# A change to a kernel

A Trainium2 kernel in raw Bass. Each change is traced through the code before it is run; then its result is given, and at the end why.

## The inputs

From the reference program:

~~~python
D_MODEL = 1024
BATCH = 1
SEQ = 1024
DEPTH = 2
EPS = 1e-6
D_ATT = D_MODEL // 2
D_HY = D_MODEL - D_ATT
ATT_HEADS = 4
ATT_V_DIM = D_ATT // ATT_HEADS
ATT_QK_DIM = ATT_V_DIM // 2
ROPE_DIM = ATT_QK_DIM // 4
ROPE_THETA = 500000.0
Q_BLOCK = 128
HY_SHORT_CONV = 3
HY_EMB_BANDS = 16
HY_EMB_DIM = 1 + 2 * HY_EMB_BANDS
HY_FILTER_FF = 64
HY_TARGET = 1e-2
HY_FAST_DECAY = 0.3
HY_SLOW_DECAY = 1.5
HY_MIN_DECAY = math.log(HY_TARGET) / HY_SLOW_DECAY
HY_MAX_DECAY = math.log(HY_TARGET) / HY_FAST_DECAY
IN_EVEN = 3 * D_ATT + 3 * D_HY
ML_HEADS = 4
ML_V_DIM = D_MODEL // ML_HEADS
ML_QK_DIM = ML_V_DIM // 2
ML_CHUNK = 128
SHORT_CONV = 3
ML_QK_W = 2 * ML_HEADS * ML_QK_DIM
IN_ODD = ML_QK_W + 2 * D_MODEL + 4 * ML_HEADS
N_GROUPS = 4
EXPERTS_PER_GROUP = 8
N_EXPERTS = N_GROUPS * EXPERTS_PER_GROUP
TOP_K = 2
D_EXPERT = D_MODEL // 2
MOE_BLOCK = 128
N_EVEN = (DEPTH + 1) // 2
N_ODD = DEPTH // 2
kernel_name = 'hybrid_diffattn_hyena_mlstm_hmoe_encoder'
~~~

The reference program's inputs, by name, type and shape:

~~~text
x: float32 [1, 1024, 1024]
mix_norm: float32 [2, 1024]
ffn_norm: float32 [2, 1024]
ev_w_in: float32 [1, 1024, 3072]
ev_q_norm: float32 [1, 64]
ev_k_norm: float32 [1, 64]
ev_lam_q1: float32 [1, 64]
ev_lam_k1: float32 [1, 64]
ev_lam_q2: float32 [1, 64]
ev_lam_k2: float32 [1, 64]
ev_subln: float32 [1, 128]
ev_hy_conv_w: float32 [1, 3, 1536]
ev_hy_conv_b: float32 [1, 1536]
ev_hy_f_w1: float32 [1, 33, 64]
ev_hy_f_b1: float32 [1, 64]
ev_hy_f_freq: float32 [1, 64]
ev_hy_f_w2: float32 [1, 64, 64]
ev_hy_f_b2: float32 [1, 64]
ev_hy_f_w3: float32 [1, 64, 1024]
ev_hy_skip: float32 [1, 512]
ev_w_out: float32 [1, 1024, 1024]
od_w_in: float32 [1, 1024, 3088]
od_conv_w: float32 [1, 3, 1024]
od_conv_b: float32 [1, 1024]
od_gate_b: float32 [1, 16]
od_out_norm: float32 [1, 1024]
od_w_out: float32 [1, 1024, 1024]
moe_wg: float32 [2, 1024, 4]
moe_bg: float32 [2, 4]
moe_we: float32 [2, 1024, 32]
moe_be: float32 [2, 32]
moe_w1: float32 [2, 32, 1024, 512]
moe_w3: float32 [2, 32, 1024, 512]
moe_w2: float32 [2, 32, 512, 1024]
~~~

## The kernel

This version passes the check below. Parts that the changes do not touch are left out, as marked.

~~~python
from contextlib import ExitStack
import numpy as np
import concourse.bass as bass
from concourse import mybir
F32 = mybir.dt.float32
F32R = mybir.dt.float32r
I32 = mybir.dt.int32
ALU = mybir.AluOpType
ACT = mybir.ActivationFunctionType
AX = mybir.AxisListType.X
P = 128
D = 1024
T = 1024
NT = T // P
KD = D // P
HALF = 512
EPS = 1e-6
AH = 4
DK = 64
# ... lines 20 to 22 left out
HC = 512 // P
FF = 64
EMB = 33
NF = 4
MH = 4
MV = 256
MVA = MV + 1
GROWS = 36
NEG = -1e30
KSCALE = 128 ** -0.5
NG = 4
EG = 8
NE = NG * EG
# ... lines 36 to 38 left out
NBLKP = 48
EMPTY = 2048
RING = 3
S_ATT, S_HY, S_OUT0, S_MOE0 = 0, 3, 6, 8
# ... lines 43 to 52 left out
def build(nc, I, out):
    ctx = ExitStack()
    with ctx:
# ... lines 56 to 68 left out
        def take(n):
            assert n <= POOL, n
            return pool[:n]
# ... lines 72 to 79 left out
        def sb(stack, name, shape, dt=F32, side=None):
            return stack.enter_context(nc.sbuf_tensor(name, shape, dt, side=side))
# ... lines 82 to 84 left out
        def sb_pair(stack, name, shape):
            at = -(-nc.sbuf_base // 32) * 32
            t = sb(stack, name, shape)
            return t, nc.alloc_sbuf_tensor_at(name + "_rest", shape, F32R, offset=at)
        ring, ring_rest = sb_pair(ctx, "ring", [P, RING, 4096])
# ... lines 90 to 95 left out
        xnT, xnL = sb_pair(ctx, "xnT", [P, KD, T])
        psum = ctx.enter_context(nc.psum_tensor("psum", [P, 8, 512], F32))
# ... lines 98 to 124 left out
        def load_chunk(sp, n):
            src = chunk_src(n)
            sp.dma_start(chunk_dst(n % RING, src), src).then_inc(chunk_in[n % RING], 16)
            issued[n % RING] = n // RING + 1
        def refill(sp, first, last, done, each):
            for n in range(first, last):
                if n + RING < S_END:
                    sp.wait_ge(done, each * (n - first + 1))
                    load_chunk(sp, n + RING)
# ... lines 134 to 139 left out
        def rest_of(out, whole, high):
            return nc.vector.tensor_tensor(out, whole, high.bitcast(F32), ALU.subtract)
        def split_product(dst, lhs, rhs, start, stop):
            nc.tensor.matmul(dst, lhs[0], rhs[0], start=start, stop=False)
            nc.tensor.matmul(dst, lhs[0], rhs[1], start=False, stop=False)
            return nc.tensor.matmul(dst, lhs[1], rhs[0], start=False, stop=stop)
        @phase
        def first_norm(src, gain):
            (gain_in, squared, mean_ok, root_ok, recip_ok, xn_ok, tr_lo, tr_hi, copied_lo, copied_hi) = take(10)
            x_in = pool[10:10 + NT // 2]
            with ExitStack() as st:
# ... lines 151 to 157 left out
                rows = src.rearrange("(j p) d -> p j d", p=P)
# ... lines 159 to 394 left out
        def attention(q, kH, kL, v, o):
            (scored, max_neg, expd, comb, turned_lo, turned_hi, wt_lo, wt_hi, summed, o_copied, lam_in, lam_ok,
             chain, q_high, q_rest) = take(15)
            with ExitStack() as st:
# ... lines 399 to 411 left out
                def pair(u):
                    b = 2 * (u % 3)
                    return psum[:, b:b + 2, :].rearrange("p a b -> p (a b)")
                with nc.Block() as block:
# ... lines 416 to 420 left out
                    def _(pe):
                        def scores(i, half):
# ... lines 423 to 429 left out
                            for n, (qs, ks) in enumerate(products):
                                for c in range(2):
                                    rows = slice(c * DK, (c + 1) * DK)
# ... lines 433 to 558 left out
        def out_route(name, yT, hs, head_gain, s0, xsrc, xdst, layer, slots, slot_gate, ctrl, xg):
# ... lines 560 to 565 left out
            with ExitStack() as st:
# ... lines 567 to 590 left out
                at = [0]
# ... lines 592 to 607 left out
                se = t("se", [P, 2, NT, EG])
# ... lines 609 to 613 left out
                both = t("both", [P, NT + 1, NE], F32R)
# ... lines 615 to 629 left out
                whole = plain[:].rearrange("p c k n -> p (c k n)")[:, 16 * (P + 3 * NBLKP):]
# ... lines 631 to 638 left out
                rows = xsrc.rearrange("(j p) d -> p j d", p=P)
                dst = xdst.rearrange("(j p) d -> p j d", p=P)
# ... lines 641 to 656 left out
                with nc.Block() as block:
# ... lines 658 to 735 left out
                    def _(pe):
                        def turn_y(j, half):
# ... lines 738 to 744 left out
                            for k in range(4):
                                at = (4 * half + k) * P
# ... lines 747 to 771 left out
                        def logits(j):
# ... lines 773 to 776 left out
                            at = j * (NG + NE)
# ... lines 778 to 811 left out
                    def _(act):
# ... lines 813 to 825 left out
                        def h_squares(j):
# ... lines 827 to 830 left out
                            for h in range(MH):
                                ins = nc.scalar.activation(h_sq[:, head(h)], hs[:, j, head(h)], ACT.Square,
# ... lines 833 to 839 left out
                        def move(j):
# ... lines 841 to 843 left out
                            nc.scalar.copy(xt[:, j % 2, 0:4, :], bank4(XT)).then_inc(copied_lo, 1)
# ... lines 845 to 869 left out
                        nc.scalar.copy(upperR[:], upper[:]).then_inc(ready, 1)
                        nc.scalar.copy(onesR[:], ones[:]).then_inc(ready, 1)
                        for j in range(NT):
# ... lines 873 to 879 left out
                            act.wait_ge(added, 2 * j + 2)
# ... lines 881 to 893 left out
                    def _(dve):
                        V = nc.vector
                        did = Tally(chain)
                        def step(ins):
                            dve.wait_ge(chain, did(ins))
# ... lines 899 to 915 left out
                        def h_scale(j):
# ... lines 917 to 922 left out
                            for h in range(MH):
                                ins = V.scalar_tensor_tensor(out=hs[:, j, head(h)], in0=hs[:, j, head(h)],
                                                             scalar=h_rs[:, j, h:h + 1], in1=h_bc[:, head(h)],
                                                             op0=ALU.mult, op1=ALU.mult)
                            ins.then_inc(h_scaled, 1)
# ... lines 928 to 932 left out
                        def add(j, c):
                            dve.wait_ge(proj, 2 * j + c + 1)
                            if c == 0:
                                dve.wait_ge(x_in[j % 3], 16 * (j // 3 + 1))
                            V.tensor_tensor(xr[:, j % 3, cols(c)], xr[:, j % 3, cols(c)], psum[:, 2 * (j % 2) + c, :],
                                            ALU.add).then_inc(added, 1)
# ... lines 939 to 1019 left out
                        V.tensor_tensor(ex[:, :, NG:NG + 1], mm[:, 1, :].unsqueeze(2), mm[:, 0, :].unsqueeze(2),
                                        ALU.subtract).then_inc(shifted, 1)
# ... lines 1022 to 1085 left out
        def hyena_project(z, yT, xnH, o, gain, post, hidden, consts):
# ... lines 1087 to 1089 left out
            with ExitStack() as st:
# ... lines 1091 to 1094 left out
                acc = sb(st, "conv_acc", [P, 2, T])
# ... lines 1096 to 1103 left out
                STEPS = 3 * HC
# ... lines 1105 to 1110 left out
                def piece(u):
                    return slice((u % 2) * 512, (u % 2 + 1) * 512)
                def head(h):
                    return slice(h * DV, (h + 1) * DV)
                def block_of(w, i):
                    c, ct = divmod(i, HC)
                    return w(S_HY + c)[:, :, ct * P:(ct + 1) * P]
                def x_piece(n):
                    half, quad = divmod(n, 2)
                    return (slice(None), slice(4 * quad, 4 * quad + 4), slice(half * 512, (half + 1) * 512))
                with nc.Block() as block:
                    @block.sync
                    def _(sp):
                        sp.dma_start(g_bc[:], gain.partition_broadcast(P)).then_inc(gain_in, 16)
                        sp.dma_start(cw[:], I["hy_conv_w"]).then_inc(weights_in, 16)
                        sp.dma_start(cb[:], I["hy_conv_b"]).then_inc(weights_in, 16)
                        for t, src in ((zp, I["c_positions"]), (w1, I["hy_w1"]), (w2, I["hy_w2"]), (fb, I["hy_fb"]),
# ... lines 1128 to 1134 stand in the diff
                            pe.wait_ge(scaled, j + 1)
                            if j >= 2:
                                pe.wait_ge(copied, j - 1)
                            for k in range(AH):
                                last = nc.tensor.transpose(psum[:, TURN + j % 2, k * P:(k + 1) * P],
                                                           o[:, j, k * P:(k + 1) * P], ident[:])
                            last.then_inc(turned, 1)
                        def hidden_layer(u):
                            if u == 0:
                                pe.wait_ge(mlp_in, 16 * 7)
                            if u < 2:
                                pe.wait_ge(copied, NT - 1 + u)
# ... lines 1147 to 1152 left out
                        for i in range(STEPS):
# ... lines 1154 to 1156 left out
                            for half in range(2):
                                ts = slice(half * 512, (half + 1) * 512)
                                for k in range(KD):
                                    if i == 0 and k % 4 == 0:
                                        pe.wait_ge(x_rest, 2 * half + k // 4 + 1)
# ... lines 1162 to 1164 left out
                            last.then_inc(proj, 1)
# ... lines 1166 to 1170 left out
                    def _(act):
# ... lines 1172 to 1174 left out
                        def squares(j):
                            if j >= 2:
                                act.wait_ge(squared, j - 1)
                            for h in range(AH):
                                ins = nc.scalar.activation(sq[:, j % 2, head(h)], o[:, j, head(h)], ACT.Square,
                                                           accum_out=ss[:, j, h:h + 1])
                            ins.then_inc(squared, 1)
# ... lines 1182 to 1184 left out
                        def move(j):
                            act.wait_ge(turned, j + 1)
                            nc.scalar.copy(yT[:, 0:4, j * P:(j + 1) * P],
                                           psum[:, TURN + j % 2, :].rearrange("p (k t) -> p k t", k=4)
                                           ).then_inc(copied, 1)
                        def split_w(i):
                            if i < STEPS:
                                if i % HC == 0:
                                    chunk_wait(act, S_HY + i // HC)
                                if i >= 2:
                                    act.wait_ge(proj, i - 1)
                                nc.scalar.copy(wH[:, i % 2, :, :], block_of(wide, i)).then_inc(w_high, 1)
                        split_w(0)
                        for n in range(4):
                            nc.scalar.copy(xnH[x_piece(n)], xnT[x_piece(n)]).then_inc(x_high, 1)
# ... lines 1200 to 1203 left out
                        for i in range(STEPS):
                            act.wait_ge(proj, i + 1)
# ... lines 1206 to 1217 left out
                            if i == MLP - 2:
                                act.wait_ge(squared, NT)
                                act.dma_start(w3b, I["hy_w3"][1]).then_inc(back_in, 16)
# ... lines 1221 to 1223 left out
                    def _(dve):
# ... lines 1225 to 1239 left out
                        def both_directions():
                            dve.wait_ge(mlp_in, 16 * 7)
                            dve.wait_ge(back_in, 16)
                            for s, op in ((0, ALU.add), (1, ALU.subtract)):
                                rows = slice(s * FF, (s + 1) * FF)
                                nc.vector.tensor_tensor(w3[rows, :], w3[rows, :], w3b[rows, :], op).then_inc(summed, 1)
# ... lines 1246 to 1249 left out
                        def scale(j):
                            dve.wait_ge(root_ok, j + 1)
                            dve.wait_ge(chain, did(nc.vector.reciprocal(rs[:, j, :], sd[:, j, :])))
                            for h in range(AH):
                                ins = nc.vector.scalar_tensor_tensor(out=o[:, j, head(h)], in0=o[:, j, head(h)],
                                                                     scalar=rs[:, j, h:h + 1], in1=g_bc[:, head(h)],
                                                                     op0=ALU.mult, op1=ALU.mult)
                            ins.then_inc(scaled, 1)
# ... lines 1258 to 1263 left out
                        for n in range(4):
                            dve.wait_ge(x_high, n + 1)
                            rest_of(xnL[x_piece(n)], xnT[x_piece(n)], xnH[x_piece(n)]).then_inc(x_rest, 1)
# ... lines 1267 to 1275 left out
                        for i in range(STEPS):
# ... lines 1277 to 1289 left out
                            dst = (z[:, ct, :], a, yT[:, 4 + ct, :])[c]
# ... lines 1291 to 1306 left out
        def hyena_filter(z, zT, hidden, consts, hs, hd, hinv):
# ... lines 1308 to 1311 left out
            with ExitStack() as st:
# ... lines 1313 to 1318 left out
                with nc.Block() as block:
                    @block.tensor
                    def _(pe):
                        def filters(n):
                            par, mt = divmod(n, NF)
                            t0 = par + 2 * mt * P
                            if n >= 2:
                                pe.wait_ge(mixed, 2 * n - 2)
                            for s in range(2):
                                rows = slice(s * FF, (s + 1) * FF)
# ... lines 1329 to 1331 left out
                        def turn(n):
                            par, mt = divmod(n, NF)
# ... lines 1334 to 1352 left out
                    def _(act):
                        def decay(n):
                            if n >= 2:
                                act.wait_ge(mixed, 2 * n - 2)
# ... lines 1357 to 1359 left out
                        for n in range(NT):
                            if n + 1 < NT:
                                decay(n + 1)
                            act.wait_ge(mixed, 2 * n + 2)
# ... lines 1364 to 1367 left out
                            if n == 0:
                                act.wait_ge(sized, 1)
                                nc.scalar.activation(total[0:1, :], hs[0:1, 0, :], ACT.Abs).then_inc(patched, 1)
                            if n % 2 == 0:
                                act.wait_ge(turned, n + 1)
                                nc.scalar.copy(zT[:, n, :], psum[:, 4, :]).then_inc(moved[0], 1)
# ... lines 1374 to 1382 left out
                    def _(dve):
# ... lines 1384 to 1389 left out
                        for n in range(NT):
# ... lines 1391 to 1393 left out
                            nc.vector.tensor_tensor(hs[:, n, :], psum[:, 2 * b, :], dec[:, b, :], ALU.mult
                                                    ).then_inc(mixed, 1)
                            nc.vector.tensor_tensor(hd[:, n, :], psum[:, 2 * b + 1, :], dec[:, b, :], ALU.mult
                                                    ).then_inc(mixed, 1)
                            if n:
                                larger(n - 1)
                            if n % 2:
                                dve.wait_ge(turned, n + 1)
                                nc.vector.tensor_copy(zT[:, n, :], psum[:, 5, :]).then_inc(moved[1], 1)
                        larger(NT - 1)
                        dve.wait_ge(normed, 1)
                        nc.vector.tensor_scalar(row[:], psum[0:1, SUM, :], EPS, None, ALU.add).then_inc(row_ok, 1)
                        dve.wait_ge(normed, 2)
# ... lines 1407 to 1424 stand in the diff
                def order_of(n, what):
                    return 2 * n + what + (n >= 3)
                MID = 6
                RESULTS = 2 * PIECES + 1
                SUMMED = PIECES - 3
                with nc.Block() as block:
                    @block.sync
                    def _(sp):
                        def load_inverse(kt):
                            sp.dma_start(inverse_table(kt), I["c_idft"][:, :, kt, :].rearrange("s p m -> p s m")
                                         ).then_inc(inv_in[kt], 16)
                        for n in range(PIECES):
# ... lines 1437 to 1443 stand in the diff
                        sp.wait_ge(done, order_of(SUMMED, 1) + 1)
                        for kt in range(2):
                            load_inverse(kt)
# ... lines 1447 to 1468 stand in the diff
                                                    inverse_table(kt)[:, s, :], start=(kt == 0 and s < 2),
                                                    stop=(kt == NF - 1 and s >= 2))
                        pe.wait_ge(copied, RESULTS)
                        for kt in range(NF):
                            pe.wait_ge(mixed, kt + 1)
                            pe.wait_ge(inv_in[kt], 16)
                            if kt < NF - 1:
                                for s in range(4):
                                    for ct in range(HC):
                                        inverse((s % 2) * HC + ct, s, kt)
                            else:
                                for i in range(2 * HC):
                                    inverse(i, i // HC, kt)
                                    inverse(i, 2 + i // HC, kt).then_inc(back, 1)
                    @block.scalar
                    def _(act):
# ... lines 1485 to 1493 stand in the diff
                            if n == 2:
                                keep(MID, mid, slice(0, 1))
                                act.wait_ge(skip_in, 16)
                            if 3 <= n < 3 + HC:
                                nc.scalar.activation(z[:, n - 3, :], z[:, n - 3, :], ACT.Copy, scale=skip[:, n - 3:n - 2]
                                                     ).then_inc(skipped, 1)
# ... lines 1500 to 1505 stand in the diff
                            [(0, 2, 1), (1, 3, 1), (2, 0, 1), (3, 1, 1)],
                            [(0, 3, 1), (1, 2, 1), (2, 1, 1), (3, 0, 1)],
                        ]
                        for kt in range(NF):
                            dve.wait_ge(copied, order_of(4 * kt + 3, 1) + 1)
                            if kt:
                                dve.wait_ge(mixed, kt)
# ... lines 1513 to 1546 stand in the diff
                            y = acc[:, i % 2, :]
                            dve.wait_ge(back, i + 1)
                            nc.vector.scalar_tensor_tensor(out=y, in0=psum[:, i, :],
                                                           scalar=hinv[:, ct:ct + 1], in1=z[:, ct, par:T:2],
                                                           op0=ALU.mult, op1=ALU.add).then_inc(added, 1)
                            dve.wait_ge(added, i + 1)
                            g = yT[:, 4 + ct, par:T:2]
                            did(nc.vector.tensor_tensor(g, g, y, ALU.mult))
                end_phase()
        @phase
        def experts(layer, slots, slot_gate, total, xg):
            (idx_ok, x_lo, x_hi, xh_ok, xl_ok, w_high, w_rest, w_used, silu_ok, hid_ok, h_turned, hh_ok, hl_ok,
             y_moved, met, yidx_ok) = take(16)
# ... lines 1560 to 1562 left out
            with ExitStack() as st:
# ... lines 1564 to 1583 left out
                def first(e):
# ... lines 1585 to 1591 left out
                def half_of(w, b, e, c, half):
                    at = c if first(e) else b + c + 1
# ... lines 1594 to 1601 left out
                with nc.Block() as block:
# ... lines 1603 to 1665 left out
                    def _(pe):
                        def product(banks, xh, xl, b, e, c, half, ks):
# ... lines 1668 to 1678 left out
                            for o, bank in enumerate(banks):
                                cols = slice(512 * o, 512 * o + 512)
                                for n, k in enumerate(ks):
                                    ins = nc.tensor.matmul(psum[:, bank, :], xh[:, k, :], w3[1][:, n, cols],
                                                           start=False, stop=(half == 1 and n == len(ks) - 1))
                            ins.then_inc(w_used, 1)
# ... lines 1685 to 1694 left out
                        def turn_hid(e):
                            pe.wait_ge(hid_ok, e + 1)
                            for k in range(4):
                                ins = nc.tensor.transpose(psum[:, 4, k * P:(k + 1) * P],
                                                          hid[:, k * P:(k + 1) * P], ident[:])
                            ins.then_inc(h_turned, 1)
# ... lines 1701 to 1738 left out
                    def _(act):
                        def split(b, e, c, half):
# ... lines 1741 to 1745 left out
                            nc.scalar.copy(half_of(wH, b, e, c, half), raw(e, c, half)).then_inc(w_high, 1)
                        def move_x(e):
                            for half, turned in ((0, x_lo), (1, x_hi)):
                                act.wait_ge(turned, e + 1)
                                nc.scalar.copy(xgH[:, 4 * half:4 * half + 4, :], quarter(half)).then_inc(xh_ok, 1)
# ... lines 1751 to 1761 left out
                        def move_hid(e):
                            act.wait_ge(h_turned, e + 1)
                            nc.scalar.copy(hidH[:], quarter(4)).then_inc(hh_ok, 1)
# ... lines 1765 to 1787 left out
                    def _(dve):
                        def rest(out, whole, high):
                            return nc.vector.tensor_tensor(out, whole, high.bitcast(F32), ALU.subtract)
# ... lines 1791 to 1794 left out
                        def move_x(e):
                            for half in range(2):
                                dve.wait_ge(xh_ok, 2 * e + half + 1)
                                ks = slice(4 * half, 4 * half + 4)
                                ins = rest(xgL[:, ks, :], quarter(half), xgH[:, ks, :])
                            ins.then_inc(xl_ok, 1)
# ... lines 1801 to 1806 left out
                        def move_hid(e):
                            dve.wait_ge(hh_ok, e + 1)
                            rest(hidL[:], quarter(4), hidH[:]).then_inc(hl_ok, 1)
# ... lines 1810 to 1834 left out
        def overflow(layer, slots, slot_gate, ctrl, total):
# ... lines 1836 to 1840 left out
            with ExitStack() as st:
# ... lines 1842 to 1859 left out
                with nc.Block() as block:
# ... lines 1861 to 1889 left out
                    def _(pe):
                        def one(i):
                            pe.wait_ge(got, 16 * (i + 1))
                            for k in range(KD):
                                ins = nc.tensor.transpose(psum[:, k // 4, (k % 4) * P:(k % 4 + 1) * P],
# ... lines 1895 to 1898 left out
                            for c in range(2):
                                wc = w[:, c, :].rearrange("p (k c) -> p k c", k=8)
                                pe.wait_ge(w_in[c], 16 * (i + 1))
                                for k in range(KD):
                                    ins = nc.tensor.matmul(psum[:, 2 + c, :], xgT[:, k, :], wc[:, k, :],
# ... lines 1904 to 1906 left out
                            for k in range(4):
                                ins = nc.tensor.transpose(psum[:, 4, k * P:(k + 1) * P], hid[:, k * P:(k + 1) * P],
# ... lines 1909 to 1913 left out
                            for half in range(2):
                                for k in range(4):
                                    ins = nc.tensor.matmul(psum[:, 5 + half, :], hidT[:, k, :],
# ... lines 1917 to 1946 left out
        def renorm(src, gain):
            (gain_in, squared, mean_ok, root_ok, recip_ok, xn_ok, tr_lo, tr_hi, copied_lo, copied_hi) = take(10)
            x_in = pool[10:10 + NT]
            with ExitStack() as st:
# ... lines 1951 to 1955 left out
                rows = src.rearrange("(j p) d -> p j d", p=P)
# ... lines 1957 to 2038 left out
        def ml_project_qk(qkT, G, xnH):
            (proj, padded, convolved, silued, weights_in, edges, evac, chain, x_high, x_rest, w_high, w_rest,
             gate_high, gate_rest) = take(14)
            with ExitStack() as st:
                up = sb(st, "ml_u_padded", [P, 2, T + 2])
                acc = sb(st, "ml_conv_acc", [P, 2, T])
# ... lines 2045 to 2155 left out
        def ml_project_vo(vA, xnH):
            (proj, evac, staged0, staged1, edges, w_high, w_rest, w_used) = take(8)
            staged = (staged0, staged1)
            with ExitStack() as st:
                so = sb(st, "ml_sigmoid_o", [P, 2, HALF])
# ... lines 2161 to 2228 left out
        def ml_gates(G, cols, colb, apr, qkT, kn):
            (bias_in, rows_ok, shifted, sized, expd, logd, ready, powered, turned, moved, flipped, diag_ok,
             chain, k_turned, k_moved) = take(15)
            with ExitStack() as st:
# ... lines 2233 to 2241 left out
                with nc.Block() as block:
                    @block.sync
                    def _(sp):
                        sp.dma_start(gb[:], I["ml_gate_b"]).then_inc(bias_in, 16)
                    @block.tensor
                    def _(pe):
                        for gate in range(2):
                            for c in range(NT):
                                dst = psum[0:GROWS, 2 * gate + c // 4, (c % 4) * P:(c % 4 + 1) * P]
# ... lines 2251 to 2279 left out
                    def _(act):
# ... lines 2281 to 2286 left out
                        for j in range(NT):
                            act.wait_ge(k_turned, j + 1)
                            nc.scalar.copy(kn[:, j, :], psum[:, 4 + j % 2, :]).then_inc(k_moved, 1)
# ... lines 2290 to 2295 left out
                    def _(dve):
                        V = nc.vector
                        did = Tally(chain)
                        def step(ins):
                            dve.wait_ge(chain, did(ins))
# ... lines 2301 to 2348 left out
        def ml_scan(qkT, kn, vA, cols, colb, apr, hs):
            (s_ok, qc_ok, v_ok, cc_ok, e_ok, w_ok, scw_ok, t_ok, num_ok, h_ok, c_ok, kw_ok, den_ok,
             chain, recip_ok) = take(15)
            with ExitStack() as st:
# ... lines 2353 to 2370 left out
                with nc.Block() as block:
# ... lines 2372 to 2440 left out
                    def _(dve):
# ... lines 2442 to 2458 left out
                        def finish(u):
# ... lines 2460 to 2487 left out
                            if c >= NT // 2:
                                dst = hs[:, n, h * MV:(h + 1) * MV]
                                dve.wait_ge(recip_ok, u + 1)
                                first = (NT - 1 - c) * 2 * MH + (1 - d) * MH + h
                                dve.wait_ge(h_ok, first + 1)
                                V.scalar_tensor_tensor(out=dst, in0=num[:, b, 0:MV], scalar=den[:, b, 1:2],
                                                       in1=dst, op0=ALU.mult, op1=ALU.add).then_inc(h_ok, 1)
# ... lines 2495 to 2503 left out
        first_norm(I["x"], I["mix_norm"][0, :])
        m0 = ctx.enter_context(ExitStack())
        with ExitStack() as mixer:
            with ExitStack() as att:
# ... lines 2508 to 2511 left out
                attention_project(q, kH, kL, v)
                yT, yL = sb_pair(mixer, "yT", [P, KD, T])
                o = yT[:, 4:8, :].rearrange("p k t -> p (k t)").rearrange("p (j c) -> p j c", j=NT)
                attention(q, kH, kL, v, o)
            with ExitStack() as hy:
                z = sb(hy, "z", [P, HC, T])
                hinv = sb(hy, "hinv", [P, HC])
                with ExitStack() as filt:
                    hidden = sb(filt, "hy_hidden", [P, T], side="right")
                    consts = [sb(filt, "hy_w3", [P, 512], side="right"), sb(filt, "hy_delta", [P, 512], side="right"),
                              sb(filt, "hy_tneg", [P, NT], side="right")]
# ... lines 2523 to 2534 stand in the diff
        m0.close()
        renorm(xs, I["mix_norm"][1, :])
        hs = xnT[:].rearrange("p k t -> p (k t)").rearrange("p (j c) -> p j c", j=NT)
        with ExitStack() as ml:
            qkT = sb(ml, "ml_qkT", [P, 8, T])
            G = sb(ml, "ml_G", [P, NT, 4 * GROWS])
            with ExitStack() as proj:
                xnH = sb(proj, "xn_high1", [P, KD, T], F32R, side="right")
                ml_project_qk(qkT, G, xnH)
                vA = sb(ml, "ml_v", [P, NT, MH, MVA])
# ... lines 2545 to 2550 left out
            ml_scan(qkT, kn, vA, cols, colb, apr, hs)
        m1 = ctx.enter_context(ExitStack())
        lists1 = moe_lists(m1, 1)
        out_route("1", None, hs, I["od_out_norm"], S_OUT1, xs, out, 1, *lists1)
# ... lines 2555 to 2561 left out
def constants():
    f = np.float32
    i = np.arange(P)
    c = {
# ... lines 2566 to 2569 left out
        "c_cap_f": np.where(i[:, None] <= i[None, :], 0.0, NEG).astype(f),
        "c_cap_b": np.where(i[:, None] >= i[None, :], 0.0, NEG).astype(f),
    }
    inv = (1.0 / (500000.0 ** (np.arange(0, ROPE, 2, dtype=np.float64) / ROPE))).astype(f)
    ang = (np.arange(T, dtype=f)[:, None] * inv[None, :]).astype(np.float64)
    cos, sin = np.cos(ang), np.sin(ang)
    def tiles(a):
        return np.ascontiguousarray(a.reshape(NT, P, -1).transpose(1, 0, 2)).astype(f)
# ... lines 2578 to 2581 left out
    ang = (f(2.0 * np.pi / T) * np.arange(T, dtype=f)[:, None] * bands[None, :]).astype(np.float64)
    c["c_positions"] = np.ascontiguousarray(
        np.concatenate([t[:, None].astype(np.float64), np.cos(ang), -np.sin(ang)], 1).T).astype(f)
    c["c_delta"] = np.abs(np.linspace(np.log(1e-2) / 1.5, np.log(1e-2) / 0.3, 512, dtype=f))
    c["c_tneg"] = np.ascontiguousarray(-t.reshape(NF, P, 2).transpose(1, 2, 0).reshape(P, NT))
    k = np.arange(512)[:, None]
    m = np.arange(512)[None, :]
    tabs = []
    for par in range(2):
        theta = 2 * np.pi * ((k * (2 * m + par)) % 2048) / 2048
        tabs.append((np.cos(theta), np.sin(theta)))
    sign = (-1.0) ** np.arange(512)
    cs = [tabs[0][0], tabs[1][0], tabs[0][1].copy(), tabs[1][1].copy()]
# ... lines 2595 to 2602 stand in the diff
    turn_of_partition = 16 * np.array([0, 4, 2, 6, 1, 5, 3, 7])[np.arange(P) % 8] + np.arange(P) // 8
    c["c_router"] = np.concatenate([
        np.arange(NG, 0, -1), np.arange(EG, 0, -1), P * (NE - 1 - np.arange(NE)), turn_of_partition - (P / 2 - 0.5),
        np.arange(NBLKP), np.arange(16)]).astype(f)
    c["c_tok"] = np.ascontiguousarray(np.arange(T).reshape(NT, P).T - EMPTY).astype(f)
    return c
def layouts(a):
    r = {
        "x": a["x"].reshape(T, D),
        "mix_norm": a["mix_norm"], "ffn_norm": a["ffn_norm"],
        "ev_w_in": a["ev_w_in"][0], "ev_w_out": a["ev_w_out"][0],
# ... lines 2614 to 2617 left out
        "ev_subln": np.tile(a["ev_subln"], (AH, 1)).reshape(AH * DV),
        "moe_w1": a["moe_w1"].reshape(2 * NE, KD, P, DE).transpose(0, 2, 1, 3).reshape(2 * NE * P, KD * DE),
        "moe_w3": a["moe_w3"].reshape(2 * NE, KD, P, DE).transpose(0, 2, 1, 3).reshape(2 * NE * P, KD * DE),
        "moe_w2": a["moe_w2"].reshape(2 * NE, 4, P, D).transpose(0, 2, 1, 3).reshape(2 * NE * P, 4 * D),
    }
    w = a["ev_hy_conv_w"][0]
    r["hy_conv_w"] = w.reshape(3, 3 * HC, P).transpose(2, 1, 0)
    r["hy_conv_b"] = a["ev_hy_conv_b"][0].reshape(3 * HC, P).T
# ... lines 2626 to 2638 left out
    for n, (src, at) in enumerate(((0, 0), (8, 32), (4, 0), (12, 32))):
# ... lines 2640 to 2659 left out
~~~

## The check

Each version is built for the chip and then run in the instruction-level simulator with its race detector on. The run must end, and the outputs must be finite and agree with the reference within bounds. A version can fail by a data race, a semaphore race, a deadlock, NaN or inf, wrong values, a read of memory that it has not written, or a refusal by the build. The simulator fills memory that was never written with NaN and refuses most reads of bytes that still belong to an earlier tile.

## Change 1, to the kernel above

~~~diff
--- before.py
+++ after.py
@@ -1128,7 +1128,6 @@
                                        (w3, I["hy_w3"][0]), (tneg, I["c_tneg"]),
                                        (delta, I["c_delta"].partition_broadcast(P))):
                             sp.dma_start(t[:], src).then_inc(mlp_in, 16)
-                        refill(sp, S_HY, S_OUT0, proj, HC)
                     @block.tensor
                     def _(pe):
                         def turn(j):
@@ -1407,18 +1406,26 @@
                         nc.vector.reciprocal(hinv[:], psum[:, SUM + 1, 0:HC]).then_inc(row_ok, 1)
                 end_phase()
         @phase
-        def hyena_transform(z, zT, both, Z, hinv, yT):
-            (done, copied, mixed, chain, skip_in, skipped, back, added) = take(8)
+        def hyena_transform(z, zT, zL, bothL, both, Z, hinv, yT):
+            (done, copied, mixed, chain, skip_in, skipped, back, added, x_high, x_rest, tab_ok) = take(11)
             BUFS = 2
             piece_ins, inv_in = pool[12:12 + BUFS], pool[14:14 + NF]
             hs, hd = both[:, 0:NT, :], both[:, NT:2 * NT, :]
             with ExitStack() as st:
-                tab = sb(st, "dft_tables", [P, BUFS, NF, P])
+                tab, tabR = sb_pair(st, "dft_tables", [P, BUFS, 2, NF, P])
                 skip = sb(st, "hy_skip", [P, HC])
                 K = sb(st, "filter_freq", [P, 4, 512])
                 acc = sb(st, "freq_acc", [P, 4, 512])
-                tmp = sb(st, "freq_tmp", [P, 4, 512])
+                tmp = sb(st, "freq_tmp", [P, 2, 512])
                 PIECES = NF * 4
+                PAIRS = [(what, 4 * par + m) for what, par in ((0, 0), (1, 0), (0, 1), (1, 1), (2, 0), (2, 1))
+                         for m in (0, 2)]
+                def high(what):
+                    return ring_rest[:, what, :].rearrange("p (n c) -> p n c", c=512)
+                def whole(what):
+                    return (zT, hs, hd)[what]
+                def rest(what):
+                    return (zL, bothL[:, 0:NT, :], bothL[:, NT:2 * NT, :])[what]
                 def inverse_table(kt):
                     return both[:, 4 * kt:4 * kt + 4, :]
                 mid = Z[0:1, 0, NF - 1, :]
@@ -1437,7 +1444,7 @@
                             if n >= BUFS:
                                 sp.wait_ge(done, order_of(n - BUFS, 1) + 1 + (n - BUFS == 2))
                             kt, t = divmod(n, 4)
-                            sp.dma_start(tab[:, n % BUFS, :, :], I["c_dft"][kt, :, t, :, :]
+                            sp.dma_start(tab[:, n % BUFS, :, :, :], I["c_dft"][kt, :, t, :, :, :]
                                          ).then_inc(piece_ins[n % BUFS], 16)
                             if n == 1:
                                 sp.dma_start(skip[:], I["hy_skip"]).then_inc(skip_in, 16)
@@ -1447,22 +1454,27 @@
                         sp.wait_ge(done, RESULTS)
                         for kt in range(2, NF):
                             load_inverse(kt)
+                        for n in range(S_OUT0, S_OUT0 + RING):
+                            load_chunk(sp, n)
                     @block.tensor
                     def _(pe):
-                        def transform(n, r, what, rows=slice(None)):
+                        def transform(n, r, what, first=True):
                             par = n % 2
                             if r >= 8:
                                 pe.wait_ge(copied, r - 7)
                             for m in range(NF):
-                                last = nc.tensor.matmul(psum[rows, r % 8, :], tab[:, n % BUFS, m, rows],
-                                                        (zT, hs, hd)[what][:, par * NF + m, :], start=(m == 0), stop=(m == NF - 1))
+                                at = par * NF + m
+                                if first and n < 4 and m % 2 == 0:
+                                    pe.wait_ge(x_rest, PAIRS.index((what, at)) + 1)
+                                last = split_product(psum[:, r % 8, :], (tabR[:, n % BUFS, 0, m, :], tabR[:, n % BUFS, 1, m, :]),
+                                                     (high(what)[:, at, :], rest(what)[:, at, :]), m == 0, m == NF - 1)
                             last.then_inc(done, 1)
                         for n in range(PIECES):
-                            pe.wait_ge(piece_ins[n % BUFS], 16 * (n // BUFS + 1))
+                            pe.wait_ge(tab_ok, n + 1)
                             transform(n, order_of(n, 0), 0)
                             transform(n, order_of(n, 1), 1 if n % 4 < 2 else 2)
                             if n == 2:
-                                transform(n, MID, 1, slice(0, 1))
+                                transform(n, MID, 1, False)
                         def inverse(i, s, kt):
                             par, ct = divmod(i, HC)
                             return nc.tensor.matmul(psum[:, i, :], Z[:, s, kt, ct * P:(ct + 1) * P],
@@ -1485,9 +1497,19 @@
                         def keep(r, dst, rows=slice(None)):
                             act.wait_ge(done, r + 1)
                             nc.scalar.copy(dst, psum[rows, r % 8, :]).then_inc(copied, 1)
+                        def cast(n):
+                            if n < PIECES:
+                                act.wait_ge(piece_ins[n % BUFS], 16 * (n // BUFS + 1))
+                                nc.scalar.copy(tabR[:, n % BUFS, :, :, :], tab[:, n % BUFS, :, :, :]).then_inc(tab_ok, 1)
+                        for n, (what, m) in enumerate(PAIRS):
+                            if n in (2, 6):
+                                cast(n // 4)
+                            nc.scalar.copy(high(what)[:, m:m + 2, :], whole(what)[:, m:m + 2, :]).then_inc(x_high, 1)
                         for n in range(PIECES):
                             kt, t = divmod(n, 4)
                             keep(order_of(n, 0), Z[:, t, kt, :])
+                            if n:
+                                cast(n + 1)
                             if t == 0 and kt:
                                 act.wait_ge(mixed, kt)
                             keep(order_of(n, 1), K[:, t, :])
@@ -1500,6 +1522,10 @@
                     @block.vector
                     def _(dve):
                         did = Tally(chain)
+                        for n, (what, m) in enumerate(PAIRS):
+                            dve.wait_ge(x_high, n + 1)
+                            rest_of(rest(what)[:, m:m + 2, :], whole(what)[:, m:m + 2, :], high(what)[:, m:m + 2, :]
+                                    ).then_inc(x_rest, 1)
                         terms = [
                             [(0, 0, 1), (1, 1, 1), (2, 2, -1), (3, 3, -1)],
                             [(0, 1, 1), (1, 0, 1), (2, 3, -1), (3, 2, -1)],
@@ -1513,34 +1539,34 @@
                             q, lo = mid, K[0:1, 3, :]
                             se, so = Z[0:1, 2, kt, :], Z[0:1, 3, kt, :]
                             for s in range(4):
-                                dst = acc if s == 0 else tmp
-                                for o in range(4):
-                                    zi, ki, _s = terms[o][s]
-                                    n = did(nc.vector.tensor_tensor(dst[:, o, :], Z[:, zi, kt, :], K[:, ki, :],
-                                                                    ALU.mult))
-                                dve.wait_ge(chain, n)
-                                if kt == 0:
-                                    zero = (2, 3) if s < 2 else (0, 1)
-                                    for o in zero:
-                                        n = did(nc.vector.memset(dst[0:1, o, :], 0.0))
-                                    if s == 2:
-                                        did(nc.vector.tensor_tensor(tmp[0:1, 2, :], se, q, ALU.mult))
-                                        n = did(nc.vector.tensor_tensor(tmp[0:1, 3, :], se, lo, ALU.mult))
-                                    if s == 3:
-                                        did(nc.vector.scalar_tensor_tensor(out=tmp[0:1, 2, :], in0=so, scalar=-1.0,
-                                                                           in1=lo, op0=ALU.mult, op1=ALU.mult))
-                                        n = did(nc.vector.tensor_tensor(tmp[0:1, 3, :], so, q, ALU.mult))
+                                for pair in ((0, 1), (2, 3)):
+                                    dst = [acc[:, o, :] if s == 0 else tmp[:, o % 2, :] for o in pair]
+                                    for o, to in zip(pair, dst):
+                                        zi, ki, _s = terms[o][s]
+                                        n = did(nc.vector.tensor_tensor(to, Z[:, zi, kt, :], K[:, ki, :], ALU.mult))
                                     dve.wait_ge(chain, n)
-                                if s:
-                                    for o in range(4):
-                                        op = ALU.add if terms[o][s][2] > 0 else ALU.subtract
-                                        into = Z[:, o, kt, :] if s == 3 else acc[:, o, :]
-                                        ins = nc.vector.tensor_tensor(into, acc[:, o, :], tmp[:, o, :], op)
-                                        if s == 3 and o == 3:
-                                            ins.then_inc(mixed, 1)
-                                        else:
-                                            n = did(ins)
-                                    dve.wait_ge(chain, n)
+                                    if kt == 0:
+                                        if pair == ((2, 3) if s < 2 else (0, 1)):
+                                            for to in dst:
+                                                n = did(nc.vector.memset(to[0:1, :], 0.0))
+                                        elif s == 2:
+                                            did(nc.vector.tensor_tensor(tmp[0:1, 0, :], se, q, ALU.mult))
+                                            n = did(nc.vector.tensor_tensor(tmp[0:1, 1, :], se, lo, ALU.mult))
+                                        elif s == 3:
+                                            did(nc.vector.scalar_tensor_tensor(out=tmp[0:1, 0, :], in0=so, scalar=-1.0,
+                                                                               in1=lo, op0=ALU.mult, op1=ALU.mult))
+                                            n = did(nc.vector.tensor_tensor(tmp[0:1, 1, :], so, q, ALU.mult))
+                                        dve.wait_ge(chain, n)
+                                    if s:
+                                        for o, to in zip(pair, dst):
+                                            op = ALU.add if terms[o][s][2] > 0 else ALU.subtract
+                                            into = Z[:, o, kt, :] if s == 3 else acc[:, o, :]
+                                            ins = nc.vector.tensor_tensor(into, acc[:, o, :], to, op)
+                                            if s == 3 and o == 3:
+                                                ins.then_inc(mixed, 1)
+                                            else:
+                                                n = did(ins)
+                                        dve.wait_ge(chain, n)
                         dve.wait_ge(skipped, HC)
                         for i in range(2 * HC):
                             par, ct = divmod(i, HC)
@@ -2523,12 +2549,13 @@
                     with ExitStack() as proj:
                         hyena_project(z, yT, sb(proj, "xn_high", [P, KD, T], F32R, side="right"), o, I["ev_subln"],
                                       1.0 - (0.8 - 0.6), hidden, consts)
-                    zT = sb(hy, "zT", [P, NT, 512])
+                    zT, zL = sb_pair(hy, "zT", [P, NT, 512])
                     both = xnT[:].rearrange("p k t -> p (k t)").rearrange("p (n c) -> p n c", c=512)
                     hs, hd = both[:, 0:NT, :], both[:, NT:2 * NT, :]
                     hyena_filter(z, zT, hidden, consts, hs, hd, hinv)
                 Z = sb(hy, "Z", [P, 4, NF, 512])
-                hyena_transform(z, zT, both, Z, hinv, yT)
+                bothL = xnL[:].rearrange("p k t -> p (k t)").rearrange("p (n c) -> p n c", c=512)
+                hyena_transform(z, zT, zL, bothL, both, Z, hinv, yT)
             lists0 = moe_lists(m0, 0)
             out_route("0", yT, None, None, S_OUT0, I["x"], xs, 0, *lists0)
         moe(0, xs, *lists0)
@@ -2595,8 +2622,10 @@
     for s in (2, 3):
         cs[s][0, :] = sign
     fwd = np.stack([a.T for a in cs])
-    c["c_dft"] = np.ascontiguousarray(
-        fwd.reshape(4, NF, P, NF, P).transpose(3, 2, 0, 1, 4)).astype(f)
+    exact = fwd.astype(f)
+    high = (exact.view(np.uint32) + np.uint32(0x800) & np.uint32(0xfffff000)).view(f)
+    parts = np.stack([high, exact - high], 1)
+    c["c_dft"] = np.ascontiguousarray(parts.reshape(4, 2, NF, P, NF, P).transpose(4, 3, 0, 1, 2, 5)).astype(f)
     inv = np.stack(cs) * (4.0 / 2048)
     inv[:, 0, :] /= 2
     c["c_idft"] = np.ascontiguousarray(inv.reshape(4, NF, P, 512).transpose(0, 2, 1, 3)).astype(f)
~~~

### Trace

1. The diff, hunk by hunk.
- 1128: drops `refill(sp, S_HY, S_OUT0, proj, HC)`, which loaded chunks 6, 7, 8 into ring slots 0, 1, 2 behind waits on `proj`.
- 1407: new arguments `zL`, `bothL`; semaphores `x_high`, `x_rest`, `tab_ok`; `tab`/`tabR` pair, twice the size; `tmp` halved; `PAIRS`, `high`, `whole`, `rest`.
- 1437: the table DMA gains a dimension.
- 1447: SP loads chunks 6..8 at the end; PE uses `split_product` on float32r operands, waits on `x_rest` and `tab_ok`; MID now writes all 128 rows.
- 1485: ACT `cast` (`tabR` from `tab`) and the high copies into `ring_rest`.
- 1500: DVE `rest_of` in place.
- 1513: the mixing loop works in pairs of outputs.
- 2523: `zT, zL` pair, `bothL` view of `xnL`.
- 2595: `c_dft` split into high and rest.

2. Semaphores. `take(11)` uses `pool[0:11]`; `piece_ins` is `pool[12:14]`, `inv_in` is `pool[14:18]`. The ranges are disjoint.

3. SBUF. `tab` goes from 2·4·128·4 = 4096 B to 8192 B; `tmp` from 8192 B to 4096 B. `sb_pair` aliases the same offset. Net growth is zero.

4. Shapes. `parts` is [4, 2, 512, 512], reshaped (t, part, m, p, kt, q); `transpose(4, 3, 0, 1, 2, 5)` gives (kt, p, t, part, m, q). `[kt, :, t, :, :, :]` is [128, 2, 4, 128], equal to `tab[:, slot]`. In the `high` expression `+` binds before `&`, so it rounds to 11 mantissa bits and `exact - high` is exact. `ring_rest[:, what, :]` holds 4096 = 8·512 elements, fitting `at` 0..7.

5. `PAIRS`, counts 1 to 12: (0,0) (0,2) (1,0) (1,2) (0,4) (0,6) (1,4) (1,6) (2,0) (2,2) (2,4) (2,6). PE n=0 waits 1, 2 for what 0 and 3, 4 for what 1. n=1 waits 5..8. n=2 uses what 2, par 0: 9, 10. n=3: 11, 12. MID (what 1, par 0) reuses blocks waited for at n=0. `x_rest` ≥ k follows DVE's `wait_ge(x_high, n + 1)`, so the high half is complete too. Every block PE reads has its wait.

6. In-place rest. DVE overwrites `zT`, `hs`, `hd` through `zL`, `bothL`. The other reader of the whole value is ACT's copy, ordered by `x_high`. In the printed lines no later reader wants the whole value. The inverse tables overwrite `both`: kt 0, 1 cover blocks 0..7 (`hs`) after `done` ≥ `order_of(13, 1) + 1` = 28 + 1 = 29 (2·13 + 1 + 1 = 28). n=13 is the last transform reading `hs` (n=14, 15 read `hd`). kt 2, 3 follow `done` ≥ 33. The DVE writes precede these through `x_rest` → PE → `done`.

7. `cast` order and slot reuse. `cast(0)` runs at PAIRS index 2, `cast(1)` at index 6 (6 // 4 = 1), then `cast(n + 1)` for n = 1..14; n=15 asks for 16 and emits nothing. That makes 16 increments in order, so `tab_ok` ≥ n+1 means piece n. Can `cast(n+1)` overwrite a slot PE still reads? It waits on the DMA of piece n+1, which SP issues after `done` covers piece n−1: n+1=2 needs 2; n+1=4 needs 5+1+1 = 7, which includes MID; n+1=15 needs 29. The DMA for piece n+2 overwrites what `cast(n)` read only after PE finished piece n, which waited on `tab_ok`. Both directions are ordered.

8. Deadlock? ACT at n=1: `keep(2)` waits `done` ≥ 3; `cast(2)` needs `done` ≥ 2, met. PE does r=3 without ACT, then takes `tab_ok` 3. At n=2: `keep(4)`, then `cast(3)` needs `done` ≥ 4. At n=3: `keep(7)` needs `done` ≥ 8, PE needs `tab_ok` 4, already given. At n=4: PE r=9 needs `copied` ≥ 2; `cast(5)` stands before `wait_ge(mixed, kt)`, and `mixed` 1 needs `copied` ≥ 9, reached by `keep(8)` at n=3. SP's closing chunk loads wait on nothing new. No cycle forms.

9. PSUM. Each result keeps bank r % 8; `start` only on the first of 12 matmuls. MID now fills bank 6 on all partitions; the previous user does not exist (r=6), and the next, r=14, waits `copied` ≥ 7. ACT's `keep` order is still 0..32. ACT reads only row 0 of it, as before.

10. The ring. ACT writes slots 0..2 at the start of the phase. Their earlier contents, chunks 3..5, were consumed in `hyena_project`, two phases earlier. SP reloads after `done` ≥ 33, when PE's last read of `high` is complete. `load_chunk` still runs once per n, on `chunk_in[n % 3]`, so counts match. The removed `refill` carried only SP waits on `proj`, guarding those loads. The loads may be in flight at phase end; the consumer's wait in `out_route` and the body of `end_phase` are left out.

11. Mixing, indices. `terms` rows give for s: o=0: (0,0),(1,1),(2,2),(3,3). At s=3 the first pair reads `Z[3]`, `Z[2]` and then writes `Z[0]`, `Z[1]`. Does the second pair read an overwritten block? o=2, s=3 is (3,1,1) and o=3 is (3,0,1): both read `Z[3]`. `se`, `so` are `Z[2]`, `Z[3]`, read before the pair's adds. `mid` is `Z[0:1, 0, 3, :]`, used at kt=0 only, while writes go to kt 0. Values are intact.

12. Mixing, kt=0 branches. s=0, 1: pair (2,3) is zeroed, pair (0,1) takes no branch. s=2, 3: pair (0,1) is zeroed, pair (2,3) takes the `elif` into `tmp[0:1, 0]`, `tmp[0:1, 1]`, which are o%2 of 2 and 3. This reproduces the old logic.

13. Mixing, same-engine order. The Trainium skill ("VectorE: DVE Perf Modes") states that the DVE's own DRAIN does not make a DVE read after a DVE write safe, and names a semaphore among what removes the stale read. Each mult group, memset group and add group ends in `dve.wait_ge(chain, n)`, before the next write of `tmp`. The final add (s=3, o=3) increments `mixed`; `n` then names the o=2 add, and the next kt starts after `dve.wait_ge(mixed, kt)`. `mixed` fires on the last add, after the o=0, 1 adds were waited for and o=2 precedes it, as in the old ordering. After kt=3 the later `acc` writes follow `back`, which follows `mixed` 4.

14. Operand legality. All matmul operands are float32r views; writers are ACT copies and DVE subtracts under the float32r names, the pattern of `xnH`/`xnL`. `tabR` is written by `cast` in place over DMA-written `tab`, so it is written under its own name before PE reads it. `rest_of` has two SBUF inputs starting at partition 0. Whether the builder or simulator objects to `both` being rewritten by DMA after `bothL`, or to the in-place cast, the Trainium skill does not say; `xnT`/`xnL` and `ring`/`ring_rest` exist as aliases for such use.

15. Precision. high·high + high·rest + rest·high drops only rest·rest, about 2⁻²⁴ relative, plus rounding of the rests. That is near fp32.

16. Weighing. No traced place yields a certain fault. The riskiest new access is the reuse of the ring for the high halves, closed by `sp.wait_ge(done, RESULTS)` before `load_chunk`, then the in-place `cast`, closed by the `piece_ins` and `done` chain. Remaining risk lies in aliasing checks and unprinted lines. The version is expected to pass.

Verdict before the run: it passes the check (chance of passing: 77 in 100).

### Result

The version passed the check. It also gave the right result on a Trainium2 chip.

## Why change 1 passed

A near version read memory that it had not written, or went out of bounds:

~~~text
RuntimeError: Attempt to read data for sbuf tensor dft_tables_rest_5029 (id: 81) accessed memory that's potentially conflicting with
  - dft_tables (line 81, 
~~~

From that version to this one:

~~~diff
--- before.py
+++ after.py
@@ -1408,5 +1408,5 @@
         @phase
         def hyena_transform(z, zT, zL, bothL, both, Z, hinv, yT):
-            (done, copied, mixed, chain, skip_in, skipped, back, added, x_high, x_rest) = take(10)
+            (done, copied, mixed, chain, skip_in, skipped, back, added, x_high, x_rest, tab_ok) = take(11)
             BUFS = 2
             piece_ins, inv_in = pool[12:12 + BUFS], pool[14:14 + NF]
@@ -1471,5 +1471,5 @@
                             last.then_inc(done, 1)
                         for n in range(PIECES):
-                            pe.wait_ge(piece_ins[n % BUFS], 16 * (n // BUFS + 1))
+                            pe.wait_ge(tab_ok, n + 1)
                             transform(n, order_of(n, 0), 0)
                             transform(n, order_of(n, 1), 1 if n % 4 < 2 else 2)
@@ -1498,9 +1498,17 @@
                             act.wait_ge(done, r + 1)
                             nc.scalar.copy(dst, psum[rows, r % 8, :]).then_inc(copied, 1)
+                        def cast(n):
+                            if n < PIECES:
+                                act.wait_ge(piece_ins[n % BUFS], 16 * (n // BUFS + 1))
+                                nc.scalar.copy(tabR[:, n % BUFS, :, :, :], tab[:, n % BUFS, :, :, :]).then_inc(tab_ok, 1)
                         for n, (what, m) in enumerate(PAIRS):
+                            if n in (2, 6):
+                                cast(n // 4)
                             nc.scalar.copy(high(what)[:, m:m + 2, :], whole(what)[:, m:m + 2, :]).then_inc(x_high, 1)
                         for n in range(PIECES):
                             kt, t = divmod(n, 4)
                             keep(order_of(n, 0), Z[:, t, kt, :])
+                            if n:
+                                cast(n + 1)
                             if t == 0 and kt:
                                 act.wait_ge(mixed, kt)
~~~

The most fragile place is the table operand of `split_product`. PE reads `tabR`, which `sb_pair` allocates at the same offset as `tab` under the name `name + "_rest"`, while SP's DMA writes the bytes as `tab`. The simulator refuses most reads of bytes that still belong to another tensor. That rule comes from the check's description and the message, not from a skill page.

The near version had no `cast`, and PE waited only on `piece_ins`. It read `dft_tables_rest_5029` over bytes last written as `dft_tables`, the pair that the message names.

Here `nc.scalar.copy(tabR[:, n % BUFS, :, :, :], tab[:, n % BUFS, :, :, :])` rewrites each piece under the name PE reads, behind the `piece_ins` wait, and `pe.wait_ge(tab_ok, n + 1)` orders PE after it. `cast(0)` and `cast(1)` run in the `PAIRS` loop and `cast(2)` to `cast(15)` in the piece loop: 16 increments in piece order. A slot is reloaded only after SP's wait on `done` covers piece `n - BUFS`.

Loading straight into `tabR` from the SP queue is no way round: the Trainium skill ("DMA: Bandwidth & Descriptors") states that a float32r destination always casts, and that only GpSimd's queue casts. The near version on a chip: not run.

The trace in hindsight. Step 14 decided it: "`tabR` is written by `cast` in place over DMA-written `tab`", with step 7's count of 16 `tab_ok` increments. Step 11 holds one false clause: at s=3 the first pair does not read `Z[2]`; its terms are (3, 3, -1) and (3, 2, -1), so both read `Z[3]`, against `K[3]` and `K[2]`. The step's conclusion stands, since the second pair's terms read neither `Z[0]` nor `Z[1]`, and `mid` lies outside kt 0. Step 14's "All matmul operands are float32r views" holds for `split_product` only; the unchanged `inverse` matmuls read `Z` and `both` as float32. The result settles step 14's doubts: the builder and simulator accept the in-place cast and the DMA rewrite of `both` after `bothL`. It also settles step 15's precision for these inputs. Step 10 rested on left-out lines (`chunk_dst`, `end_phase`, the consumer's wait in `out_route`); step 6's "no later reader" covered printed lines only. Step 13's order of the o=2 add before `mixed` leaned on "the old ordering". Step 16 ranked ring reuse first; the near version failed at the table alias.

To carry over. When a change makes an engine read the second name of an `sb_pair` alias, check that an instruction writes those bytes under that name after each DMA into the first name, and that the reader waits on that instruction rather than on the DMA.
